# A change to a kernel

A Trainium2 kernel in raw Bass. Each change is traced through the code before it is run; then its result is given, and at the end why.

## The inputs

From the reference program:

~~~python
D_MODEL = 1024
BATCH = 1
SEQ = 512
DEPTH = 1
DEC_BATCH = 1
DEC_SEQ = 512
PAST_LEN = 128
RET_HEADS = 4
RET_DK = 128
RET_DV = 256
RET_CHUNK = 128
ATT_GROUPS = ((128, 1), (512, 4), (2048, 16))
ATT_HEADS_PER_GROUP = 8
ATT_HEADS = ATT_HEADS_PER_GROUP * len(ATT_GROUPS)
ATT_DH = 64
N_EXPERTS = 16
EC_CAPACITY_FACTOR = 2
EXPERT_HIDDEN = 2048
ROPE_THETA = 10000.0
EPS = 1e-6
N_BRANCHES = 2
RQ = RET_HEADS * RET_DK
RV = RET_HEADS * RET_DV
AQ = ATT_HEADS * ATT_DH
A_OUT = ATT_HEADS_PER_GROUP * ATT_DH
IN_COLS = 2 * RQ + 2 * RV + 3 * AQ + N_BRANCHES * D_MODEL
kernel_name = "hybrid_retention_dilated_attn_ec_moe_encoder"
_drawn_inputs = setup_inputs
def setup_inputs(seed: int = 0) -> dict:
    key = jax.random.key(seed)
    ks = jax.random.split(key, 20)
    f32 = jnp.float32
    def nrm(k, shape, scale):
        return jax.random.normal(k, shape, f32) * scale
    base_decay = jnp.log(1.0 - 2.0 ** (-5.0 - jnp.arange(RET_HEADS, dtype=f32)))
    return {
        "x_prompt": nrm(ks[0], (BATCH, SEQ, D_MODEL), 1.0),
        "x_sample": nrm(ks[1], (DEC_BATCH, DEC_SEQ, D_MODEL), 1.0),
        "norm_mix": 1.0 + nrm(ks[2], (DEPTH, D_MODEL), 0.02),
        "w_in": nrm(ks[3], (DEPTH, D_MODEL, IN_COLS), D_MODEL ** -0.5),
        "ret_log_decay_fwd": base_decay[None] * jnp.exp(nrm(ks[4], (DEPTH, RET_HEADS), 0.1)),
        "ret_log_decay_bwd": base_decay[None] * jnp.exp(nrm(ks[5], (DEPTH, RET_HEADS), 0.1)),
        "ret_norm": 1.0 + nrm(ks[6], (DEPTH, RV), 0.02),
        "w_ret_out": nrm(ks[7], (DEPTH, RV, D_MODEL), RV ** -0.5),
        "w_att_out": nrm(ks[8], (DEPTH, A_OUT, D_MODEL), A_OUT ** -0.5),
        "w_out": nrm(ks[9], (DEPTH, D_MODEL, D_MODEL), D_MODEL ** -0.5),
        "norm_ffn": 1.0 + nrm(ks[10], (DEPTH, D_MODEL), 0.02),
        "w_router": nrm(ks[11], (DEPTH, D_MODEL, N_EXPERTS), D_MODEL ** -0.5),
        "w_exp_gate": nrm(ks[12], (DEPTH, N_EXPERTS, D_MODEL, EXPERT_HIDDEN), D_MODEL ** -0.5),
        "w_exp_up": nrm(ks[13], (DEPTH, N_EXPERTS, D_MODEL, EXPERT_HIDDEN), D_MODEL ** -0.5),
        "w_exp_down": nrm(ks[14], (DEPTH, N_EXPERTS, EXPERT_HIDDEN, D_MODEL), EXPERT_HIDDEN ** -0.5),
        "norm_final": 1.0 + nrm(ks[15], (D_MODEL,), 0.02),
    }
def setup_inputs(seed=0):
    import zlib
    import numpy as np
    out = dict(_drawn_inputs(seed))
    spreads = {}
    factors = {'norm_mix': 3.18, 'ret_norm': 4.974, 'norm_ffn': 3.349, 'norm_final': 2.857}
    for name, (base, spread) in spreads.items():
        noise = np.random.default_rng([zlib.crc32(name.encode()), seed]).standard_normal(out[name].shape)
        drawn = base * np.exp(spread * noise) if base else spread * noise
        out[name] = __import__('jax').numpy.asarray(drawn.astype(out[name].dtype))
    for name, factor in factors.items():
        out[name] = (out[name] * factor).astype(out[name].dtype)
    return out
~~~

## The kernel

This version passes the check below. Parts that the changes do not touch are left out, as marked.

~~~python
from contextlib import ExitStack, contextmanager
import numpy as np
import concourse.bass as bass
from concourse import mybir
F32 = mybir.dt.float32
F32R = mybir.dt.float32r
BF16 = mybir.dt.bfloat16
F16 = mybir.dt.float16
U32 = mybir.dt.uint32
ALU = mybir.AluOpType
ACT = mybir.ActivationFunctionType
AXX = mybir.AxisListType.X
P = 128
D = 1024
KC = D // P
T = 512
NB = 2
NT = T // P
RH, RDK, RDV = 4, 128, 256
# ... lines 20 to 22 left out
CAP = 2 * T // NE
# ... lines 24 to 27 left out
NA, NBC, NC = 256, 384, 256
COLS = NC // P
UNIT = KC * NBC
HEADS_LOOP = RH - 1
PIECES = ((0, 3), (3, 6), (6, 8))
PER_HEAD = {"w": 6, "piece": 18, "proj": 24, "tr": 30, "sc": 20, "out": 6, "turn": 16, "rope": 16, "ret": 1,
            "score": 8, "step": 8, "link": 11}
PER_COL = {"w": 4, "piece": 4, "proj": 4 * COLS, "mix": COLS, "hi": COLS}
PER_BATCH = {"proj": 136, "mix": 8, "lo": 12}
HEAD_TILES = 96
# ... lines 38 to 44 stand in the diff
RAW_SLOTS, SPLIT_SLOTS = 8, 4
EARLY_SPLITS = 3
UNITS = NE * 24
START = 1
class Tally:
    def __init__(self, slots=1):
        self.slots, self.items, self.laps, self.k = slots, 0, 0, 0
    def n(self, more=0):
        return self.items + (self.k + more)
# ... lines 54 to 57 left out
    def lap(self):
# ... lines 59 to 75 left out
def head_schedule():
    order = "P S0 P D0 P P T0 S1 P U0 D1 P P T1 S2 P U1 D2 P P T2 S3 P U2 D3 P"
    tiles = [(u, i) for u in range(3) for i in range(NT)]
# ... lines 79 to 91 left out
    assert not tiles and not behind
    return out
def attention_schedule(tail):
    extra = {0: (("T", 3),), 1: (("U", 3),), 2: (("V",), ("G",)), 3: (("K", 0), ("K", 1)),
# ... lines 96 to 108 left out
def opening_schedule(follows):
    words = attention_schedule(False)
    if follows:
        with_tile = {0: (("H", 0), ("L", 1), ("N", 2), ("M", 3), ("H", 1)), 1: (("L", 2), ("N", 3), ("H", 2)),
# ... lines 113 to 120 stand in the diff
            out.extend(with_tile.get(n, ()))
            n += 1
# ... lines 123 to 129 stand in the diff
        out.extend(ahead[i:i + 1])
    out += [("D", 1, 0), *ahead[NT:NT + 1], ("M", 0), ("D", 1, 1), *ahead[NT + 1:], ("N", 0), ("M", 1), ("D", 1, 2), ("L", 0), ("N", 1), ("M", 2),
            ("D", 1, 3)]
    if last:
# ... lines 134 to 137 left out
FIRST_COLUMN = {(0, 0): (("T", 3),), (0, 1): (("U", 3), ("V",), ("G",)), (1, 0): (("K", 0), ("K", 1)),
# ... lines 139 to 148 left out
def hybrid_encoder(nc, x, w_a, w_b, w_c, w_ca, w_d, w_router, gain_c, gain_rows, decays, norm_final,
# ... lines 150 to 152 left out
    with ctx:
        base = 16512
        cursor = [base]
        def put(name, shape, dt, at=None):
# ... lines 157 to 162 left out
        ident, _, _ = put("ident", [P, P], F32)
        tables_at = cursor[0]
        rope_r, _, _ = put("rope_r", [P, NT, 2, RDK // 2], F32)
        rope_a, _, _ = put("rope_a", [P, RES, 2, DH // 2], F32)
        mask0, _, _ = put("mask0", [P, 7 * P], BF16)
        mask12, _, _ = put("mask12", [P, 2 * P], BF16)
        dist, _, _ = put("dist", [P, 2, 7 * P], F16)
        tables_end = cursor[0]
        gain, _, _ = put("gain", [P, KC], F32)
        decay_all, _, _ = put("decay_all", [P, RH, 2], F32)
        router, _, _ = put("router", [P, KC, NE], F32)
        small, small_at, _ = put("small", [P, 64], F32)
# ... lines 175 to 177 left out
        rstd = small[:, 8:12]
# ... lines 179 to 186 left out
        x_rstd = small[:, 60:64]
# ... lines 188 to 194 left out
        eps = small[:, 42:43]
        row_ms = small[:, 60:61]
        row_inv = small[:, 61:62]
        h_hi, h_at, _ = put("h_hi", [P, KC, T], F32R)
        h_lo, _, _ = put("h_lo", [P, KC, T], F32R)
        ret_t, ret_at, _ = put("ret_t", [P, KC, T], F32)
        att_t, att_at, _ = put("att_t", [P, HP, T], F32)
        xr, _, _ = put("xr", [P, NT, D], F32, at=h_at)
        gain_row, _, _ = put("gain_row", [P, D], F32, at=att_at)
        gain_ffn, _, _ = put("gain_ffn", [P, D], F32, at=att_at + 4 * D)
        w_at = cursor[0]
        w_raw = [put(f"w_raw{i}", [P, UNIT], F32)[0] for i in range(2)]
        w_hi = [put(f"w_hi{i}", [P, UNIT], F32R)[0] for i in range(2)]
        w_lo = [put(f"w_lo{i}", [P, UNIT], F32R)[0] for i in range(2)]
# ... lines 209 to 216 left out
        norm2_t, _, _ = put("norm2_t", [P, KC, P], F32, at=att_at)
        xt, _, _ = put("xt", [P, NT, D], F32, at=ret_at)
        r_lo, _, _ = put("r_lo", [P, KC, T], F32R, at=ret_at)
# ... lines 220 to 223 left out
        prob_t, prob_at, _ = put("prob_t", [P, 2, RES + 2, T], F32)
        rqk_t, _, _ = put("rqk_t", [P, 2, T], F32)
        v_r, _, _ = put("v_r", [P, NT, RDV], F32)
        swish, _, _ = put("swish", [P, NT, RDV], F32)
        rot1 = [put(f"rot1_{i}", [P, 256], F32)[0] for i in range(2)]
        rot2 = [put(f"rot2_{i}", [P, 256], F32)[0] for i in range(2)]
        v_next, _, _ = put("v_next", [P, NT - 1, P], F32)
        assert cursor[0] <= 229344, cursor[0]
        sd, _, sd_size = put("sd", [P, NT, T], F32, at=prob_at + 8192)
        decay, _, _ = put("decay", [P, 7 * P], F32, at=prob_at + 8192 + sd_size)
        cursor[0] = area
        gates, _, _ = put("gates", [P, 2, COLS, T], F32)
        a_hi, _, _ = put("a_hi", [P, HP, T], F32R)
        a_lo, _, _ = put("a_lo", [P, HP, T], F32R, at=att_at)
        r_hi, _, _ = put("r_hi", [P, KC, T], F32R)
        assert cursor[0] == prob_at + 8192
        mixed_hi, _, _ = put("mixed_hi", [P, KC, T], F32R)
        mixed_lo, _, _ = put("mixed_lo", [P, KC, T], F32R)
        assert cursor[0] <= 229344
        cursor[0] = area
        norm2, _, _ = put("norm2", [P, NT, D], F32)
        xr2, _, _ = put("xr2", [P, NT, D], F32)
        best, _, _ = put("best", [48, CAP], F32)
        best_at, _, _ = put("best_at", [48, CAP], U32)
        best_f, _, _ = put("best_f", [48, CAP], F32)
        assert cursor[0] <= area + 36864
        aff, _, _ = put("aff", [P, NT, NE], F32, at=prob_at + 8192 + 2 * 4 * KC * T)
        cursor[0] = w_at
        m_raw = [put(f"m_raw{i}", [P, MK, MN], F32)[0] for i in range(2)]
        m_gate, _, _ = put("m_gate", [P, NE], F32)
        m_index, _, _ = put("m_index", [P, NE], U32)
        gate_now, _, _ = put("gate_now", [P, 8], F32)
        index_get, _, _ = put("index_get", [P, 8], U32)
        index_add, _, _ = put("index_add", [P, 8], U32)
# ... lines 258 to 261 left out
        final_gain, _, _ = put("final_gain", [P, D], F32)
# ... lines 263 to 268 left out
        hid_hi, _, _ = put("hid_hi", [P, KC, P], F32R)
        hid_lo, _, _ = put("hid_lo", [P, KC, P], F32R)
# ... lines 271 to 280 left out
        xs, _, _ = put("xs", [P, D], F32)
        xs_hi, _, _ = put("xs_hi", [P, KC, P], F32R)
        xs_lo, _, _ = put("xs_lo", [P, KC, P], F32R)
        m_swish, _, _ = put("m_swish", [P, MN], F32)
        hid, _, _ = put("hid", [P, MN], F32)
        scaled, _, _ = put("scaled", [P, D], F32)
# ... lines 287 to 295 left out
        def sem(name):
            return ctx.enter_context(nc.semaphore(name))
# ... lines 298 to 302 left out
        s_wraw = [sem(f"weights_loaded{i}") for i in range(2)]
        s_whi = sem("weights_hi")
        s_wlo = [sem(f"weights_lo{i}") for i in range(2)]
# ... lines 306 to 308 left out
        s_tr_free = [sem(f"transposed_read{i}") for i in range(2)]
# ... lines 310 to 312 left out
        s_out_free = [sem(f"outputs_read{i}") for i in range(2)]
        s_gated = sem("outputs_gated")
        s_link = sem("vector_step_done")
# ... lines 316 to 321 stand in the diff
        s_bias = sem("half_mean_square_scaled")
        s_std = sem("deviation_ready")
        s_xn = sem("tile_normalised")
# ... lines 325 to 335 left out
        s_exp = sem("probabilities")
        s_prob = sem("probabilities_scaled")
        s_merged = sem("merged")
# ... lines 339 to 345 stand in the diff
        s_aff = sem("affinities")
        s_store_x = [sem(f"mixed_tokens_stored{i}") for i in range(NT)]
        s_store_n = [sem(f"normalised_tokens_stored{i}") for i in range(NT)]
# ... lines 349 to 351 left out
        s_mraw = [sem(f"expert_weights_loaded{i}") for i in range(RAW_SLOTS)]
# ... lines 353 to 362 left out
        s_gather = sem("tokens_gathered")
# ... lines 364 to 392 left out
        def all_read(eng, frees, t, but=0):
            done = Tally(2)
            done.items, done.laps, done.k = t.items, t.laps, t.k - but
            eng.wait_ge(frees[0], START + done.lap + done.slot)
            eng.wait_ge(frees[1], START + done.lap)
        def natural(i):
            return slice(i * P, (i + 1) * P)
        def head_rows(a):
            return slice(DH * a, DH * (a + 1))
# ... lines 402 to 404 left out
        def tile_read(eng, proj):
            eng.wait_ge(s_proj_free[proj.slot], START + proj.lap + 1)
# ... lines 407 to 415 left out
        def _(sp):
            sp.dma_start(ident[:, :], ident_c).then_inc(s_ident, 16)
            t = {"w": Tally(2)}
            w = t["w"]
            def load_unit(src, size):
                sp.wait_ge(s_wlo[w.slot], START + w.lap)
                sp.dma_start(w_raw[w.slot][:, 0:size], src).then_inc(s_wraw[w.slot], 16)
                w.k += 1
            def load_retention(h):
                for u in range(3):
                    load_unit(w_a[h, u], KC * NA)
# ... lines 427 to 441 stand in the diff
                load_retention(RH - 1)
                with rolled(sp, D // NC, t, {"w": 4}) as n:
                    load_unit(w_c[n, 0], KC * NC)
                    load_unit(w_c[n, 1], KC * NC)
                    load_unit(w_ca[n], HP * NC)
                    load_unit(w_c[n, 2], KC * NC)
                load_unit(w_d[0], KC * NC)
                load_unit(w_d[1], KC * NC)
                sp.wait_ge(s_proj, done + GATES_DONE)
                apart(sp, s_apart_sp)
                for i in range(NT):
                    sp.dma_start(xr[:, i, :], x_res[b, i]).then_inc(s_xr[i], 16)
                sp.wait_ge(s_proj, done + ATT_OUT_DONE)
                apart(sp, s_apart_sp)
                sp.dma_start(gain_ffn[:, :], gain_rows[1]).then_inc(s_gain2, 16)
                if b < NB - 1:
                    sp.dma_start(gain_row[:, :], gain_rows[0]).then_inc(s_gain, 16)
                load_unit(w_d[2], KC * NC)
                load_unit(w_d[3], KC * NC)
# ... lines 461 to 473 stand in the diff
                    .then_inc(s_mraw[raw.slot], 16)
                raw.k += 1
                unit.k += 1
# ... lines 477 to 483 left out
            def load_expert(e, last):
# ... lines 485 to 487 left out
                if not last:
# ... lines 489 to 493 left out
            with rolled(sp, NE - 1, mt, {"raw": 24, "unit": 24}) as e:
                load_expert(e, False)
            load_expert(NE - 1, True)
            sp.wait_ge(s_added, 16 * (NE - 1))
            for i in range(NB * NT):
                sp.dma_start(y_tile[i][:, :], y[P * i:P * (i + 1), :]).then_inc(s_y[i], 16)
            for i in range(NB * NT):
                sp.wait_ge(s_yout, i + 1)
                sp.dma_start(out[i // NT, i % NT], y_tile[i][:, :]).then_inc(s_stored[i % 2], 16)
            sp.wait_ge(s_rows_stored, 16)
        @block.gpsimd
        def _(pool):
            for each in primed:
                pool.sem_inc(each, START)
# ... lines 508 to 514 left out
            turn, mix, proj, w, piece = t["turn"], t["mix"], t["proj"], t["w"], t["piece"]
# ... lines 516 to 520 left out
            def split_piece(size, part):
                lo, hi = PIECES[part]
                cols = slice(size // 8 * lo, size // 8 * hi)
                piece.k += 1
                pool.wait_ge(s_whi, piece.n())
                apart(pool, s_apart_pool)
                ins = pool.tensor_tensor(w_lo[w.slot][:, cols], w_raw[w.slot][:, cols],
                                         w_hi[w.slot][:, cols].bitcast(F32), ALU.subtract)
                if hi == 8:
                    ins.then_inc(s_wlo[w.slot], 1)
                    w.k += 1
            def run(schedule, sizes=None):
                sizes = list(sizes) if sizes else None
                for what, *arg in schedule:
                    if what == "P":
                        if sizes is None or arg[0] == 0:
                            add_rotation()
                        proj.k += 1
                    if what == "W" and sizes is None:
                        piece.k += 1
                        if arg[0] == len(PIECES) - 1:
                            w.k += 1
                    elif what == "W":
                        split_piece(sizes[0], arg[0])
                        if arg[0] == len(PIECES) - 1:
                            sizes.pop(0)
            def opening_piece(part):
# ... lines 548 to 559 stand in the diff
            def seam_step(what, arg, b):
                if what == "D":
                    half, i = arg
                    if half == 0 and i < 2:
                        w.k += 1
                        piece.k += 1
                    if half == 1:
                        tile_read(pool, proj)
                        apart(pool, s_apart_pool)
                        pool.dma_start(y_res[b, i], xr2[:, i, :]).then_inc(s_store_x[i], 16)
                    proj.k += 1
                elif what == "F":
# ... lines 572 to 578 stand in the diff
                for what, *arg in opening_schedule(b > 0):
                    if what == "P":
                        run([(what, *arg)])
                    elif what == "W":
# ... lines 583 to 585 left out
                with rolled(pool, HEADS_LOOP, t, PER_HEAD):
                    run(head_schedule(), (KC * NA, KC * NA, KC * NBC))
# ... lines 588 to 590 left out
                piece.k += PER_COL["piece"] * (D // NC) + 1
# ... lines 592 to 602 left out
            for i in range(EARLY_SPLITS):
                pool.wait_ge(s_mhi, i + 1)
                pool.tensor_tensor(m_lo[i][:, :, :], m_raw[i][:, :, :], m_hi[i][:, :, :].bitcast(F32),
                                   ALU.subtract).then_inc(s_mlo, 1)
            all_stored(pool, NB)
            def gather(e, nth):
# ... lines 609 to 617 left out
                ).then_inc(s_gather, 16)
            def add(e, nth):
                pool.tensor_copy(index_add[:, 0:1], m_index[:, bass.ds(e, 1)]).then_inc(s_igot, 1)
                pool.wait_ge(s_igot, nth)
                pool.wait_ge(s_scaled, START + e + 1)
# ... lines 623 to 632 left out
            pool.wait_ge(s_gather, 16)
            gather(1, 1)
            with pool.Fori(0, NE - 2) as e:
                pool.wait_ge(s_mtr, e * 6 + 6)
                pool.wait_ge(s_gather, e * 16 + 32)
# ... lines 638 to 647 left out
            ).then_inc(s_gather, 16)
# ... lines 649 to 659 left out
        def _(pe):
            t = some("w", "proj", "tr", "sc", "out", "rope", "ret", "step")
            w, proj, tr, sc, outs = t["w"], t["proj"], t["tr"], t["sc"], t["out"]
            def project(cols, chunks, hi, lo, tokens, opening=None):
                sl = w.slot
                wh = w_hi[sl][:, 0:chunks * cols].rearrange("p (c n) -> p c n", c=chunks)
# ... lines 666 to 675 stand in the diff
                last.then_inc(s_proj, 1)
                proj.k += 1
            def project_out(half, i, mixed):
                pe.wait_ge(s_proj_free[proj.slot], START + proj.lap)
                blocks = [a[:, :].rearrange("p (k n) -> p k n", n=NC) for a in (d_hi, d_lo, last_hi, last_lo)]
                for c in range(KC):
# ... lines 682 to 688 left out
                    for n, (a, v) in enumerate(((mixed_hi, wh), (mixed_hi, wl), (mixed_lo, wh))):
                        for u, each in enumerate(v):
                            last = pe.matmul(ps_proj[:, proj.slot, 0:2 * NC] if half == 0 else
# ... lines 692 to 694 left out
                last.then_inc(s_proj, 1)
                proj.k += 1
            def project_turned(chunks, hi, lo, cc, ready=None):
                sl = w.slot
                wh = w_hi[sl][:, 0:chunks * NC].rearrange("p (c n) -> p c n", c=chunks)
                wl = w_lo[sl][:, 0:chunks * NC].rearrange("p (c n) -> p c n", c=chunks)
                pe.wait_ge(s_proj_free[proj.slot], START + proj.lap)
                for c in range(chunks):
                    if ready is not None and c in ready:
                        pe.wait_ge(s_lo, ready[c])
                    for n, (v, a) in enumerate(((wh, hi), (wl, hi), (wh, lo))):
                        last = pe.matmul(ps_proj[:, proj.slot, :], v[:, c, natural(cc)], a[:, c, :],
                                         start=c == n == 0, stop=c == chunks - 1 and n == 2)
                last.then_inc(s_proj, 1)
                proj.k += 1
            def unit_ready():
                pe.wait_ge(s_wlo[w.slot], START + w.lap + 1)
            def transposes(ins, rows=P, cols=P):
                pe.wait_ge(s_tr_free[tr.slot], START + tr.lap)
                if rows < P:
                    apart(pe, s_apart_pe)
                for j, a in enumerate(ins):
                    last = pe.transpose(ps_tr[0:cols, tr.slot, rows * j:rows * (j + 1)], a,
                                        ident[0:rows, 0:rows])
                last.then_inc(s_tr, 1)
                tr.k += 1
            def attention_step(what, arg):
# ... lines 722 to 736 left out
                elif what == "D":
# ... lines 738 to 741 left out
                    for g in (1, 2):
                        for a in range(2):
                            last = pe.matmul(ps_sc[:, a, P * (g - 1):P * g], qk_t[g][head_rows(a), 0, natural(r)],
                                             qk_t[g][head_rows(a), 1, natural(r)], start=True, stop=True)
                            if g == 2:
                                last.then_inc(s_sc, 1)
# ... lines 748 to 755 left out
                elif what == "V":
# ... lines 757 to 762 left out
                    for g in (1, 2):
                        for r in range(RES):
                            for a in range(2):
                                last = pe.matmul(ps_out[head_rows(a), a, natural(r)], v_a[g][:, r, head_rows(a)],
                                                 prob_t[:, a, RES + g - 1, natural(r)],
                                                 start=False, stop=g == 2 and r == RES - 1)
                                if g == 2 and r == RES - 1:
                                    last.then_inc(s_out, 1)
                                    outs.k += 1
            def retention_step(what, arg):
                ret = t["ret"]
                if what == "K":
# ... lines 775 to 777 left out
                    pe.wait_ge(s_sc_free[sc.slot], START + sc.lap)
# ... lines 779 to 781 left out
                elif what == "O":
# ... lines 783 to 786 left out
                    pe.wait_ge(s_out_free[outs.slot], START + outs.lap)
                    for j in range(NT):
                        last = pe.matmul(ps_out[:, outs.slot, 0:RDV], sd[:, j, natural(i)], v_r[:, j, :],
                                         start=j == 0, stop=j == NT - 1)
                    last.then_inc(s_out, 1)
# ... lines 792 to 798 left out
            turned, operand = {}, {}
            def seam_step(what, arg, b):
                i = arg[-1]
                if what == "D":
                    half = arg[0]
                    if i == 0:
                        for _ in range(2):
                            unit_ready()
                            w.k += 1
                    project_out(half, i, b * PER_BATCH["mix"])
                elif what == "H":
                    pe.wait_ge(s_xn, (b + 1) * NT + i + 1)
                    for half in range(2):
# ... lines 812 to 827 stand in the diff
                elif what == "B":
                    pe.wait_ge(s_aff, b * NT + i + 1)
                    transposes([aff[:, i, :]], cols=NE)
            def run(schedule, kind, b=None):
                for what, *arg in schedule:
                    if what == "P":
                        u, i = arg
                        opening = None
                        if kind == "open" and u == 0:
                            all_read(pe, s_tr_free, tr, but=tr.k - turned[i])
                            if i == 0:
                                opening = b
                        elif i == 0:
                            unit_ready()
                        project(NA if kind == "head" else NBC, KC, h_hi, h_lo, natural(i), opening)
# ... lines 843 to 884 left out
            for a in (best_f, best):
                pe.wait_ge(s_best, 1)
                pe.wait_ge(s_tr_free[tr.slot], START + tr.lap)
# ... lines 888 to 891 left out
            unit, slot, mtr, step = mt.values()
            def use(ps, hi, lo, chunk, first, last):
                pe.wait_ge(s_mlo, unit.n(1))
# ... lines 895 to 916 left out
            def expert_transposes(ins):
                for half in range(2):
                    if mtr.k >= 2:
                        pe.wait_ge(s_tlo, mtr.n(-1))
                    for j in range(4):
                        last = pe.transpose(ps_t[:, half, natural(j)], ins[:, natural(4 * half + j)],
                                            ident[:, :])
                    last.then_inc(s_mtr, 1)
# ... lines 925 to 928 left out
            def token_transposes(nth):
                pe.wait_ge(s_gather, nth)
# ... lines 931 to 963 left out
        def _(act):
# ... lines 965 to 967 left out
            def split_unit(size, part=None):
                lo, hi = (0, 8) if part is None else PIECES[part]
                cols = slice(size // 8 * lo, size // 8 * hi)
# ... lines 971 to 976 left out
            def split_out(n):
                act.wait_ge(s_wraw[w.slot], w.lap * 16 + 16)
                act.wait_ge(s_proj, START + began[0])
                act.activation(out_hi[n], shaped(w_raw[w.slot], n), ACT.Copy).then_inc(s_whi, 1)
# ... lines 981 to 984 left out
            def projected(dst, src):
                act.wait_ge(s_proj, START + proj.n(1))
# ... lines 987 to 993 left out
            def attention_step(what, arg, tail, opening=0):
                score = t["score"]
                if what == "R":
# ... lines 997 to 1001 left out
                    act.activation(dst[:, :, P * i:P * (i + 1)],
                                   ps_tr[:, tr.slot, 0:2 * P].rearrange("p (a n) -> p a n", a=2),
                                   ACT.Copy).then_inc(s_tr_free[tr.slot], 1)
# ... lines 1005 to 1007 left out
                elif what == "D":
                    sc.k += 2
                    for a in range(2):
                        act.wait_ge(s_sm, START + score.n(1))
# ... lines 1012 to 1014 left out
                elif what == "T":
                    r = arg[0]
                    if r == 0:
                        act.wait_ge(s_out, START + outs.n())
                    for a in range(2):
                        act.wait_ge(s_tr, tr.n(1))
                        act.activation(prob_t[:, a, 0:RES, natural(r)],
                                       ps_tr[:, tr.slot, :].rearrange("p (a n) -> p a n", a=RES),
                                       ACT.Copy).then_inc(s_tr_free[tr.slot], 1)
# ... lines 1024 to 1026 left out
                elif what == "V":
                    outs.k += 2
                    if tail:
                        all_read(act, s_proj_free, proj)
                        act.wait_ge(s_out, START + outs.n())
                        act.activation(v_a[0][:, 0:NT - 1, :], v_next[:, :, :], ACT.Copy)
            def retention_step(what, arg):
# ... lines 1034 to 1041 left out
                elif what == "O":
# ... lines 1043 to 1047 left out
                    if i == NT - 1:
                        act.wait_ge(s_rvar, ret.n(1))
                        act.activation(ret_rstd, ret_inv, ACT.Sqrt).then_inc(s_rrstd, 1)
# ... lines 1051 to 1055 left out
            def seam_step(what, arg, b):
                i = arg[-1]
                if what == "X":
# ... lines 1059 to 1062 left out
                    act.wait_ge(s_eps, 1)
                    act.wait_ge(s_xms, (b + 1) * NT + i + 1)
                    act.activation(x_ms[:, i:i + 1], x_ms[:, i:i + 1], ACT.Sqrt, bias=eps, scale=1.0 / D)\
                        .then_inc(s_xstd, 1)
                elif what == "D":
# ... lines 1068 to 1073 left out
                    cols = slice(T * half, T * (half + 1))
                    sums = half_ms if half == 0 else ms
                    act.activation(norm2[:, NORM2_PLACE[i], cols], xr2[:, i, cols], ACT.Square,
                                   accum_out=sums[:, i:i + 1]).then_inc(s_ms, 1)
                    proj.k += 1
                    if half == 1:
                        act.wait_ge(s_bias, b * NT + i + 1)
                        act.wait_ge(s_ms, (2 * b + 1) * NT + i + 1)
                        act.activation(ms[:, i:i + 1], ms[:, i:i + 1], ACT.Sqrt, bias=half_bias[:, i:i + 1],
# ... lines 1083 to 1093 stand in the diff
                        all_read(act, s_proj_free, proj)
                    for half in range(2):
                        act.wait_ge(s_tr, tr.n(1))
                        operand_hi(h_hi[:, 4 * half:4 * half + 4, natural(i)],
                                   ps_tr[:, tr.slot, :].rearrange("p (c n) -> p c n", c=4))
                        tr.k += 1
                elif what == "N":
# ... lines 1101 to 1103 left out
                    act.activation(norm2_t[:, 0:4, :], ps_tr[:, tr.slot, :].rearrange("p (c n) -> p c n", c=4),
                                   ACT.Copy).then_inc(s_tr_free[tr.slot], 1)
# ... lines 1106 to 1112 left out
            def run(schedule, kind, sizes, tail=False, b=None):
                sizes = list(sizes)
                for what, *arg in schedule:
# ... lines 1116 to 1121 left out
                    elif what == "P":
# ... lines 1123 to 1125 left out
                        if kind != "head":
                            t["turn"].k += 1
                            if (u, i) == (0, 0) and not tail:
                                act.wait_ge(s_out, START + outs.n())
# ... lines 1130 to 1139 left out
                            projected((v_r if u == 1 else swish)[:, i, :], ps_proj[:, proj.slot, 0:NA])
                        proj.k += 1
                    elif what in "RSDTUV":
                        attention_step(what, arg, tail, b if kind == "open" else 0)
# ... lines 1144 to 1149 stand in the diff
                run(opening_schedule(b > 0), "open", (bb, bb, a), b=b)
                if b == 0:
                    act.wait_ge(s_tables, 16 * n_tables)
                with rolled(act, HEADS_LOOP, t, PER_HEAD):
# ... lines 1154 to 1156 left out
                def mixed_his(first):
                    for cc in range(COLS):
                        act.wait_ge(s_merged, START + t["mix"].n(1))
# ... lines 1160 to 1200 left out
                def next_column(n, last=None):
                    for what, u, cc in column_schedule(False):
# ... lines 1203 to 1206 left out
                        if u < 2:
                            act.wait_ge(s_proj, START + proj.n(1))
# ... lines 1209 to 1222 left out
            raw, slot, unit, done, mtr, step = mt.values()
            def split_units(n=4):
                for _ in range(n):
                    act.wait_ge(s_mraw[raw.slot], raw.lap * 16 + 16)
                    if unit.k >= SPLIT_SLOTS:
                        act.wait_ge(s_used, unit.n(1 - SPLIT_SLOTS))
# ... lines 1229 to 1326 left out
        def _(dve):
# ... lines 1328 to 1334 left out
            def split_unit(size, part=None):
                lo, hi = (0, 8) if part is None else PIECES[part]
                cols = slice(size // 8 * lo, size // 8 * hi)
                dve.wait_ge(s_whi, t["piece"].n(1))
                ins = dve.tensor_tensor(w_lo[w.slot][:, cols], w_raw[w.slot][:, cols],
# ... lines 1340 to 1376 left out
            def attention_step(what, arg, att_head):
# ... lines 1378 to 1380 left out
                elif what == "S":
                    dve.wait_ge(s_tr, tr.n())
                    dve.wait_ge(s_sm, START + score.n())
# ... lines 1384 to 1393 left out
                elif what == "D":
                    dve.wait_ge(s_tr, tr.n())
                    for a in range(2):
# ... lines 1397 to 1405 left out
                        dve.tensor_scalar(shift[:, a:a + 1], top[:, 2 * a:2 * a + 1], top[:, 2 * a + 1:2 * a + 2],
                                          -DH ** -0.5, ALU.max, ALU.mult).then_inc(s_sm, 1)
# ... lines 1408 to 1412 left out
                elif what == "U":
                    r = arg[0]
                    if r == 0:
                        dve.wait_ge(s_out, START + outs.n())
                    dve.wait_ge(s_tr, tr.n(1))
                    dve.tensor_copy(prob_t[:, :, RES:RES + 2, natural(r)],
                                    ps_tr[:, tr.slot, :].rearrange("p (a g n) -> p a g n", a=2, g=2))\
                        .then_inc(s_tr_free[tr.slot], 1)
                    tr.k += 1
                elif what == "V":
                    for a in range(2):
                        dve.wait_ge(s_out, START + outs.n(1))
# ... lines 1425 to 1427 left out
            def retention_step(what, arg, ret_head):
                ret = t["ret"]
                if what == "G":
# ... lines 1431 to 1433 left out
                    dve.scalar_tensor_tensor(decay[:, :], dist[:, 0, :], decay_cur[:, 0:1], decay[:, :],
                                             ALU.mult, ALU.add).then_inc(s_dexp, 1)
                elif what == "K":
# ... lines 1437 to 1440 left out
                    at = P * (NT - 1 - j)
# ... lines 1442 to 1445 left out
                elif what == "O":
# ... lines 1447 to 1449 left out
                    dve.wait_ge(s_out, START + outs.n(1))
                    dve.tensor_tensor(swish[:, i, :], ps_out[:, outs.slot, 0:RDV], swish[:, i, :],
                                      ALU.mult).then_inc(s_gated, 1)
                    outs.k += 1
                    if i == NT - 1:
                        all_read(dve, s_out_free, outs)
                        inverse(ret_inv, ret_ms, RDV).then_inc(s_rvar, 1)
                        dve.wait_ge(s_rrstd, ret.n(1))
                        for k in range(NT):
                            last = dve.tensor_scalar(swish[:, k, :], swish[:, k, :], ret_rstd[:, k:k + 1],
                                                     None, ALU.mult)
                        last.then_inc(s_rn, 1)
                elif what == "A":
                    c = arg[0]
                    dve.wait_ge(s_tr, tr.n(1))
                    dve.tensor_copy(ret_t[:, ret_head * 2 + c, :], ps_tr[:, tr.slot, :])\
                        .then_inc(s_tr_free[tr.slot], 1)
# ... lines 1467 to 1469 left out
            def seam_step(what, arg, b):
                i = arg[-1]
                if what == "X":
# ... lines 1473 to 1478 stand in the diff
                elif what == "D":
                    half = arg[0]
                    cols = slice(T * half, T * (half + 1))
# ... lines 1482 to 1487 left out
                    else:
                        dve.wait_ge(s_ms, 2 * b * NT + i + 1)
                        dve.tensor_scalar(half_bias[:, i:i + 1], half_ms[:, i:i + 1], 1.0 / D, EPS,
                                          ALU.mult, ALU.add).then_inc(s_bias, 1)
                    dve.wait_ge(s_proj, START + proj.n(1))
                    dve.tensor_tensor(xr2[:, i, cols], ps_proj[:, proj.slot, :], xr[:, i, cols], ALU.add)\
                        .then_inc(s_proj_free[proj.slot], 1)
# ... lines 1495 to 1501 stand in the diff
                        dve.wait_ge(s_tr, tr.n(1))
                        blk = (slice(None), slice(4 * half, 4 * half + 4), natural(i))
                        operand_lo(h_lo[blk], ps_tr[:, tr.slot, :].rearrange("p (c n) -> p c n", c=4),
                                   h_hi[blk]).then_inc(s_tr_free[tr.slot], 1)
                        tr.k += 1
                elif what == "M":
                    if i == 0:
# ... lines 1509 to 1516 stand in the diff
                    dve.tensor_copy(norm2_t[:, 4:8, :],
                                    ps_tr[:, tr.slot, :].rearrange("p (c n) -> p c n", c=4))\
                        .then_inc(s_tr_free[tr.slot], 1)
# ... lines 1520 to 1523 left out
                elif what == "E":
                    dve.wait_ge(s_raff, b * NT + i + 1)
                    then(dve.reciprocal(soft_sum[:, i:i + 1], soft_sum[:, i:i + 1]))
                    dve.tensor_scalar(aff[:, i, :], aff[:, i, :], soft_sum[:, i:i + 1], None, ALU.mult)\
                        .then_inc(s_aff, 1)
                elif what == "B":
                    dve.wait_ge(s_tr, tr.n(1))
                    dve.tensor_copy(aff_pad[0][32:32 + NE, :].rearrange("n (q r) -> n r q", r=RES)[:, i, :],
                                    ps_tr[0:NE, tr.slot, 0:P]).then_inc(s_tr_free[tr.slot], 1)
                    tr.k += 1
            def run(schedule, kind, sizes, att_head, ret_head, b=None):
                sizes = list(sizes) if sizes else None
                for what, *arg in schedule:
                    if what in "XFHMNLEB" and kind == "open":
                        seam_step(what, arg, b - 1)
                    elif what == "W" and kind == "head":
                        t["piece"].k += 1
# ... lines 1541 to 1561 left out
            def operand_lo(dst, src, hi, scale=None):
                dve.wait_ge(s_hi, t["hi"].n(1))
                if scale is None:
                    ins = dve.tensor_tensor(dst, src, hi.bitcast(F32), ALU.subtract)
                else:
                    ins = dve.scalar_tensor_tensor(dst, src, scale, hi.bitcast(F32), ALU.mult, ALU.subtract)
# ... lines 1568 to 1570 left out
            dve.memset(eps, EPS).then_inc(s_eps, 1)
            a, bb = KC * NA, KC * NBC
            for b in range(NB):
# ... lines 1574 to 1584 left out
                def gated(u, cc):
                    dve.wait_ge(s_proj, START + proj.n(1))
                    dve.wait_ge(s_proj_free[proj.slot], START + proj.lap)
# ... lines 1588 to 1636 left out
            for r in range(CAP // 8):
# ... lines 1638 to 1640 left out
                ins = dve.max_index(best_at[:, eight], best[:, eight], left[:, :])
                if r < CAP // 8 - 1:
                    ins = dve.match_replace(rest[:, :], best[:, eight], left[:, :], -1.0)
# ... lines 1644 to 1658 left out
            raw, slot, unit, done, mtr, step = mt.values()
# ... lines 1660 to 1675 left out
            def part(a, half):
# ... lines 1677 to 1787 left out
def units(w):
    n, rows, cols = w.shape
    return np.ascontiguousarray(w.reshape(n, rows // P, P, cols).transpose(0, 2, 1, 3).reshape(n, P, -1))
def kernel(**inputs):
# ... lines 1792 to 1799 left out
    def cols(m, at, n):
# ... lines 1801 to 1804 left out
    w_b = units(np.stack([np.concatenate([cols(m, 512 * grp + P * h, P) for m in (xq, xk, xv)], axis=1)
# ... lines 1806 to 1812 left out
    gain_rows = np.ascontiguousarray(np.stack([np.broadcast_to(a[n].reshape(D), (P, D))
# ... lines 1814 to 1820 left out
    ins = {
# ... lines 1822 to 1829 left out
    ins = {f"in_{n}": v for n, v in ins.items()}
# ... lines 1831 to 1840 left out
~~~

## The check

Each version is built for the chip and then run in the instruction-level simulator with its race detector on. The run must end, and the outputs must be finite and agree with the reference within bounds. A version can fail by a data race, a semaphore race, a deadlock, NaN or inf, wrong values, a read of memory that it has not written, or a refusal by the build. The simulator fills memory that was never written with NaN and refuses most reads of bytes that still belong to an earlier tile.

## Change 1, to the kernel above

~~~diff
--- before.py
+++ after.py
@@ -38,7 +38,9 @@
 GATES_DONE = HEAD_TILES + (4 * (D // NC) - 2) * COLS
 ATT_OUT_DONE = GATES_DONE + COLS
 COLUMNS_DONE = ATT_OUT_DONE + COLS
-OPENING = ((0, 5), (5, 8))
+OPENING = ((0, 3), (3, 5), (5, 8))
+OPENING_ENGINE = ("pool", "dve", "pool")
+FIRST_LOAD = 5
 NORM2_PLACE = (0, 3, 1, 2)
 MK = 2
 MN = 1024
@@ -113,8 +115,8 @@
                      2: (("L", 3), ("H", 3)), 3: (("E", 0), ("E", 1)),
                      4: (("E", 2), ("E", 3), ("B", 0), ("B", 1)), 5: (("B", 2), ("B", 3))}
     else:
-        with_tile = {0: (("X", 0), ("F", 0), ("X", 1), ("H", 0), ("F", 1), ("X", 2), ("H", 1)),
-                     1: (("X", 3), ("H", 2)), 2: (("H", 3),)}
+        with_tile = {0: (("X", 0), ("F", 0), ("F", 1), ("H", 0), ("F", 2), ("X", 1), ("X", 2), ("X", 3)),
+                     1: (("H", 1),), 2: (("H", 2),), 3: (("H", 3),)}
     out, n = [], 0
     for word in words:
         if word[0] == "P":
@@ -123,7 +125,7 @@
         out.append(word)
     return out
 def closing_schedule(last):
-    ahead = () if last else (("X", 0), ("X", 1), ("X", 2), ("X", 3), ("F", 0), ("F", 1))
+    ahead = () if last else (("X", 0), ("X", 1), ("X", 2), ("X", 3), ("F", 0), ("F", 1), ("F", 2))
     out = []
     for i in range(NT):
         out.append(("D", 0, i))
@@ -316,6 +318,7 @@
         s_gain = sem("gain_row_loaded")
         s_gain2 = sem("second_gain_row_loaded")
         s_eps = sem("epsilon_ready")
+        s_warm = sem("roots_table_loaded")
         s_xms = sem("token_mean_square_ready")
         s_xstd = sem("token_deviation_ready")
         s_ms = sem("mean_square_ready")
@@ -339,7 +342,8 @@
         s_gate = sem("first_gates_ready")
         s_mixed = sem("mixed_operand_ready")
         s_n2 = sem("router_tile_normalised")
-        s_fpiece = sem("first_unit_piece_split")
+        s_wfirst = sem("first_unit_part_loaded")
+        s_fpiece = [sem(f"first_unit_piece_split{i}") for i in range(len(OPENING) - 1)]
         s_logit = sem("logits_done")
         s_max = sem("logits_maximum")
         s_raff = sem("router_exponentials")
@@ -427,15 +431,24 @@
             def load_attention(h):
                 for u in range(3):
                     load_unit(w_b[h, u], KC * NBC)
-            def load_tokens(b):
-                for i in range(NT):
+            def load_tokens(b, tiles):
+                for i in tiles:
                     sp.dma_start(xt[:, i, :], x_res[b, i]).then_inc(s_x[i], 16)
-                    if b == 0 and i == 1:
-                        sp.dma_start(gain_row[:, :], gain_rows[0]).then_inc(s_gain, 16)
-            load_tokens(0)
+            def load_first_unit():
+                sp.wait_ge(s_wlo[w.slot], START + w.lap)
+                part = FIRST_LOAD * NBC
+                sp.dma_start(w_raw[w.slot][:, 0:part], w_b[0, 0][:, 0:part]).then_inc(s_wfirst, 16)
+                sp.dma_start(w_raw[w.slot][:, part:KC * NBC], w_b[0, 0][:, part:KC * NBC]).then_inc(s_wraw[w.slot], 16)
+                w.k += 1
+            load_tokens(0, range(1))
+            sp.dma_start(gain_row[:, :], gain_rows[0]).then_inc(s_gain, 16)
             for b in range(NB):
                 done = START + b * PER_BATCH["proj"]
-                load_attention(0)
+                load_first_unit()
+                if b == 0:
+                    load_tokens(0, range(1, NT))
+                load_unit(w_b[0, 1], KC * NBC)
+                load_unit(w_b[0, 2], KC * NBC)
                 with rolled(sp, HEADS_LOOP, t, {"w": 6}) as h:
                     load_retention(h)
                     load_attention(h + 1)
@@ -461,13 +474,15 @@
                 if b < NB - 1:
                     sp.wait_ge(s_proj, done + COLUMNS_DONE)
                     apart(sp, s_apart_sp)
-                    load_tokens(b + 1)
+                    load_tokens(b + 1, range(NT))
             sp.wait_ge(s_proj, START + NB * PER_BATCH["proj"])
             sp.dma_start(final_gain[:, :], norm_final).then_inc(s_final_gain, 16)
             mt = {"raw": Tally(RAW_SLOTS), "unit": Tally()}
             def load_expert_unit(src):
                 raw, unit = mt["raw"], mt["unit"]
                 if unit.k >= RAW_SLOTS:
+                    if unit.k == RAW_SLOTS:
+                        sp.wait_ge(s_gather, 16)
                     sp.wait_ge(s_mlo, unit.n(1 - RAW_SLOTS))
                     apart(sp, s_apart_sp)
                 sp.dma_start(m_raw[raw.slot][:, :, :], src.rearrange("(c p) n -> p c n", p=P))\
@@ -548,12 +563,14 @@
                 lo, hi = OPENING[part]
                 cols = slice(NBC * lo, NBC * hi)
                 piece.k += 1
+                if OPENING_ENGINE[part] != "pool":
+                    return
                 pool.wait_ge(s_whi, piece.n())
                 apart(pool, s_apart_pool)
                 ins = pool.tensor_tensor(w_lo[w.slot][:, cols], w_raw[w.slot][:, cols],
                                          w_hi[w.slot][:, cols].bitcast(F32), ALU.subtract)
-                if part == 0:
-                    ins.then_inc(s_fpiece, 1)
+                if part < len(OPENING) - 1:
+                    ins.then_inc(s_fpiece[part], 1)
                 else:
                     ins.then_inc(s_wlo[w.slot], 1)
                     w.k += 1
@@ -572,7 +589,7 @@
                     opening_piece(arg[0])
                 elif what == "M":
                     i = arg[0]
-                    pool.wait_ge(s_n2, b * NT + i + 1)
+                    pool.wait_ge(s_n2, 2 * (b * NT + i + 1))
                     apart(pool, s_apart_pool)
                     pool.dma_start(normed_res[b, i], norm2[:, NORM2_PLACE[i], :]).then_inc(s_store_n[i], 16)
             for b in range(NB):
@@ -666,10 +683,11 @@
                 wl = w_lo[sl][:, 0:chunks * cols].rearrange("p (c n) -> p c n", c=chunks)
                 pe.wait_ge(s_proj_free[proj.slot], START + proj.lap)
                 for c in range(chunks):
-                    if opening is not None and c == 0:
-                        pe.wait_ge(s_fpiece, opening + 1)
-                    elif opening is not None and c == OPENING[1][0]:
-                        unit_ready()
+                    for k, (at, _) in enumerate(OPENING):
+                        if opening is not None and c == at and k < len(OPENING) - 1:
+                            pe.wait_ge(s_fpiece[k], opening + 1)
+                        elif opening is not None and c == at:
+                            unit_ready()
                     for n, (a, v) in enumerate(((hi, wh), (hi, wl), (lo, wh))):
                         last = pe.matmul(ps_proj[:, proj.slot, 0:cols], a[:, c, tokens], v[:, c, :],
                                          start=c == n == 0, stop=c == chunks - 1 and n == 2)
@@ -812,16 +830,17 @@
                         transposes([xt[:, i, natural(4 * half + j)] for j in range(4)])
                     turned[i] = tr.k
                 elif what == "N":
-                    pe.wait_ge(s_n2, b * NT + i + 1)
                     for half in range(2):
+                        pe.wait_ge(s_n2, 2 * (b * NT + i) + half + 1)
                         transposes([norm2[:, NORM2_PLACE[i], natural(4 * half + j)] for j in range(4)])
                     operand[i] = tr.k
                 elif what == "L":
-                    all_read(pe, s_tr_free, tr, but=tr.k - operand[i])
                     if i == 0:
                         all_read(pe, s_sc_free, sc)
                         all_read(pe, s_out_free, outs)
                     for c in range(KC):
+                        if c % 4 == 0:
+                            all_read(pe, s_tr_free, tr, but=tr.k - operand[i] + 1 - c // 4)
                         last = pe.matmul(logits[i], norm2_t[:, c, :], router[:, c, :],
                                          start=c == 0, stop=c == KC - 1)
                     last.then_inc(s_logit, 1)
@@ -1083,11 +1102,14 @@
                                        scale=1.0 / D).then_inc(s_std, 1)
                 elif what == "F":
                     lo, hi = OPENING[i]
-                    act.wait_ge(s_wraw[w.slot], w.lap * 16 + 16)
+                    if hi <= FIRST_LOAD:
+                        act.wait_ge(s_wfirst, 16 * (b + 2))
+                    else:
+                        act.wait_ge(s_wraw[w.slot], w.lap * 16 + 16)
                     act.wait_ge(s_proj, START + began[0])
                     act.activation(w_hi[w.slot][:, NBC * lo:NBC * hi], w_raw[w.slot][:, NBC * lo:NBC * hi], ACT.Copy)\
                         .then_inc(s_whi, 1)
-                    if i == 1:
+                    if i == len(OPENING) - 1:
                         w.k += 1
                 elif what == "H":
                     if i == 0:
@@ -1144,6 +1166,8 @@
                     elif what in "GKOA":
                         retention_step(what, arg)
                 assert not sizes
+            act.wait_ge(s_eps, 1)
+            act.activation(x_rstd[:, 0:1], eps, ACT.Sqrt).then_inc(s_warm, 1)
             for b in range(NB):
                 began[0] = proj.n()
                 a, bb, c = KC * NA, KC * NBC, KC * NC
@@ -1473,6 +1497,7 @@
                     dve.wait_ge(s_xstd, (b + 1) * NT + i + 1)
                     if i == 0:
                         dve.wait_ge(s_gain, 16 * (b + 2))
+                        dve.wait_ge(s_warm, 1)
                     then(dve.reciprocal(x_rstd[:, i:i + 1], x_ms[:, i:i + 1]))
                     dve.scalar_tensor_tensor(xt[:, i, :], xt[:, i, :], x_rstd[:, i:i + 1], gain_row[:, :],
                                              ALU.mult, ALU.mult).then_inc(s_xn, 1)
@@ -1495,7 +1520,12 @@
                     proj.k += 1
                 elif what == "F":
                     t["piece"].k += 1
-                    if i == 1:
+                    if OPENING_ENGINE[i] == "dve":
+                        cols = slice(NBC * OPENING[i][0], NBC * OPENING[i][1])
+                        dve.wait_ge(s_whi, t["piece"].n())
+                        dve.tensor_tensor(w_lo[w.slot][:, cols], w_raw[w.slot][:, cols],
+                                          w_hi[w.slot][:, cols].bitcast(F32), ALU.subtract).then_inc(s_fpiece[i], 1)
+                    if i == len(OPENING) - 1:
                         w.k += 1
                 elif what == "H":
                     for half in range(2):
@@ -1509,8 +1539,10 @@
                         dve.wait_ge(s_gain2, 16 * (b + 1))
                     dve.wait_ge(s_std, b * NT + i + 1)
                     then(dve.reciprocal(rstd[:, i:i + 1], ms[:, i:i + 1]))
-                    dve.scalar_tensor_tensor(norm2[:, NORM2_PLACE[i], :], xr2[:, i, :], rstd[:, i:i + 1],
-                                             gain_ffn[:, :], ALU.mult, ALU.mult).then_inc(s_n2, 1)
+                    for half in range(2):
+                        cols = slice(T * half, T * (half + 1))
+                        dve.scalar_tensor_tensor(norm2[:, NORM2_PLACE[i], cols], xr2[:, i, cols], rstd[:, i:i + 1],
+                                                 gain_ffn[:, cols], ALU.mult, ALU.mult).then_inc(s_n2, 1)
                 elif what == "N":
                     tr.k += 1
                     dve.wait_ge(s_tr, tr.n(1))
~~~

### Trace

1. The hunks in order.
 - `OPENING` goes from two to three parts: chunks 0–3, 3–5, 5–8. `OPENING_ENGINE` gives the low-half subtract of part 1 to the vector engine. `FIRST_LOAD = 5`.
 - `opening_schedule` and `closing_schedule` are reordered and gain `("F", 2)`.
 - New `s_warm` and `s_wfirst`; `s_fpiece` becomes a list of two.
 - SP: `load_tokens(b, tiles)`, `load_first_unit` (two DMAs into `w_raw[w.slot]`), new order of token and weight loads, and a wait on `s_gather` when `unit.k == RAW_SLOTS`.
 - Pool: `opening_piece` returns early for part 1; the `M` store waits for `2 * (...)`.
 - PE: `project` waits per part, `N` waits per half, `L` waits per half of `norm2_t`.
 - ACT: `F` waits on `s_wfirst` or `s_wraw`; a Sqrt warm-up writes `x_rstd[:, 0:1]`.
 - DVE: wait on `s_warm`; `F` part 1 subtracts into `w_lo`; `M` is in two halves.

2. Schedules. For batch 0 the words at tile 0 are X0, F0, F1, H0, F2, X1, X2, X3, then H1, H2, H3 before tiles 1, 2, 3. For the seam, `ahead` has seven words: indices 0..3 are X0..X3, `ahead[NT:NT+1]` is F0, and `ahead[NT+1:]` is F1, F2. Every word appears once, so no part is dropped.

3. Do the piece counts agree? ACT increments `s_whi` once per F, three in all. Pool does `piece.k += 1` before its early return, and DVE does it for every F. Pool part 0 waits for 1, DVE part 1 for 2, Pool part 2 for 3, in batch 0. Each engine advances `w.k` at part 2 only, so all parts use the same slot. Counts close.

4. First-unit load. `.then_inc(s_wfirst, 16)` covers chunks 0–5, and `s_wraw` covers 5–8. ACT parts 0 and 1 have `hi` 3 and 5, so both wait `16 * (b + 2)`; with b = -1 that is 16, and at the seam with b = 0 it is 32. Part 2 has `hi` 8 and waits on `s_wraw` at `w.lap * 16 + 16`. Each part reads only landed bytes. One increment of 16 per lap on each semaphore keeps the counts unshared.

5. PE part waits. At c = 0 the wait is `s_fpiece[0] >= opening + 1`, at c = 3 `s_fpiece[1]`, and at c = 5 `k` is 2 and `unit_ready()` runs. `s_fpiece[0]` comes from Pool and `s_fpiece[1]` from DVE, one increment per batch. PE therefore reads each `w_lo` part only after its writer; later tiles follow in PE order.

6. Who may overwrite `w_raw[0]`, now that two engines read it for the low halves? SP's only guard in `load_unit` is `sp.wait_ge(s_wlo[w.slot], START + w.lap)`. Batch 0: unit 0 is slot 0 lap 0, unit 1 is slot 1 lap 0, unit 2 (`w_b[0, 2]`) is slot 0 lap 1. Unit 2 waits `s_wlo[0] >= 2`, where START supplies 1 and one increment supplies the other.
 - That increment is on Pool's part 2, `ins.then_inc(s_wlo[w.slot], 1)`. Pool's part 0 precedes it, while part 1 returns at `if OPENING_ENGINE[part] != "pool": return`.
 - DVE's part 1 reads `w_raw[w.slot][:, cols]`, columns 1152 to 1920, and signals only `s_fpiece[1]`. In the printed code that semaphore is waited on by PE alone.
 - The unit 2 DMA writes columns 0 to 3072 of the same buffer, so the addresses overlap.

7. Does an indirect chain order DVE's part 1 before Pool's part 2? Pool's part 2 waits `s_whi` 3, from ACT's F2. In batch 0, ACT runs F1, H0, F2. H0 needs the transposes, which need `s_xn`, which DVE raises in X0, before its F1. The two halves of H0 use the two transpose slots, whose first laps are primed, so DVE's H0 is not required. `operand_hi` is left out, so this batch alone is not wholly settled.

8. The seam settles it. For b = 0 the order is D(1,1), F1, F2, N0. On ACT, F1 and F2 are adjacent, with waits on `s_wfirst`, `s_wraw` and `s_proj` only. Before its F2, Pool has waited in D(1,1) on `s_proj_free` and in M0 on `s_n2`, both raised by DVE before its F1. Pool then waits on `s_whi` and increments `s_wlo[0]`.
 - SP has issued 3 + 18 + 3 + 16 + 4 = 44 units, so the first unit of batch 1 is slot 0 lap 22. Its unit 46 is slot 0 lap 23, guarded by `s_wlo[0] >= START + 23`, which Pool's F2 supplies. Unit 45's guard is `s_wlo[1]`, from an earlier unit.
 - No edge leads from DVE's F1 to that DMA. The Trainium skill's architecture page says engines synchronize only through semaphores and that unsynced access to the same memory is a real hazard. The read and the overwrite are unordered.

9. Would timing hide it? Part 1 is 768 columns on DVE and Pool's part 2 is 1152 columns, so in a typical run DVE finishes first and the values stay right. A typical duration is not an order, and the race detector asks for an order.

10. Remaining places. `M` raises `s_n2` twice per tile, and Pool's `2 * (b * NT + i + 1)` covers both halves before the DMA. PE's `N` waits 2(bNT + i) + half + 1, so each transposed half is written. `L` at c = 0 uses `but` one larger, covering ACT's half; at c = 4 it covers DVE's half too.

11. Warm-up. ACT waits `s_eps`, writes `x_rstd[:, 0:1]`, and raises `s_warm`. DVE waits on it before its reciprocal into the same column, so the two writes are ordered.

12. `sp.wait_ge(s_gather, 16)` needs the first gather, which follows routing. Pool's three early splits need only loaded slots 0–2, below `RAW_SLOTS` = 8. The printed lines show no cycle, though `load_expert` is partly left out.

13. Forecast. Counts, waits on landed weights and legality hold up. What does not is DVE's read of `w_raw` in part 1: Pool's `s_wlo` increment no longer speaks for every reader, and SP's reload of the slot is ordered after Pool's reads but not after DVE's. This is unordered on every schedule, so a data race is the expected first failure. The remaining doubt is whether the detector sees it when timing is benign.

Verdict before the run: it fails with a data race (chance of passing: 14 in 100).

### Result

The version failed with a data race.

~~~text
RaceCondition: Single-core race (core 0)
WRITE(w_raw0_68) without proper synchronization with prior op READ(w_raw0_68) which is DVE instruction #5, but this WRITE is only synchronized with DVE instructions through #4. The current op is SDMA packets on HWDGE queue of SP (qSPDynamicHW) engines 0,1,2,3,4,5,6,7,8,9,10,11,12,13,14,15 (#9 on engine 0).
Prior Instruction I-9567 : DVE TensorTensor wait:S[weights_hi]>=2 out=[dt.float32r@w_lo0_72_set+1152:[[3072, 128], [1, 768]]] in=[dt.float32@w_raw0_68_set+1152:[[3072, 128], [1, 768]], dt.float32@w_hi0_70_set+1152:[[3072, 128], [1, 768]]] op=AluOpType.subtract  update:S[first_unit_piece_split1]++1
Current Instruction I-165 :  SP DMACopy wait:S[weights_lo0]>=2 out=[dt.float32@w_raw0_68_set:[[3072, 128], [1, 3072]]] in=[dt.float32@in_w_b_set+786432:[[3072, 128], [1, 3072]]] queue=qSPDynamicHW mode=Copy oob_is_err=True cce_op=AluOpType.bypass single_packet=False ant_dge_precooked=True  update:S[weights_loaded0]+=16
~~~

## Trying a fix

Step 6 names this fault, step 8 its lack of order: I-9567, DVE instruction #5, reads `w_raw0` columns 1152 to 1920; I-165 on SP reloads them after `weights_lo0` >= 2. Pool must wait for `s_fpiece[1]` before part 2, so `s_wlo` covers both readers in each batch.

~~~diff
--- before.py
+++ after.py
@@ -560,4 +560,5 @@
                         if arg[0] == len(PIECES) - 1:
                             sizes.pop(0)
+            parts_elsewhere = [0] * len(OPENING)
             def opening_piece(part):
                 lo, hi = OPENING[part]
@@ -565,5 +566,10 @@
                 piece.k += 1
                 if OPENING_ENGINE[part] != "pool":
+                    parts_elsewhere[part] += 1
                     return
+                if part == len(OPENING) - 1:
+                    for k, engine in enumerate(OPENING_ENGINE):
+                        if engine != "pool":
+                            pool.wait_ge(s_fpiece[k], parts_elsewhere[k])
                 pool.wait_ge(s_whi, piece.n())
                 apart(pool, s_apart_pool)
~~~

Pool's last part now follows DVE's read, so the `s_wlo` increment orders SP's reload after both readers. The new wait counts 1, then 2, matching one DVE increment per batch; DVE's part 1 needs ACT's split but no later Pool work, so no cycle shows. No increment or buffer changes. The remaining risk is a fault at the seam, or in the gather wait, that this early race hid. Chance of passing: 77 in 100.

The patched version passed the check.

The run confirms that Pool's wait on `s_fpiece` orders SP's reload behind both readers in both batches, and that the new waits end; the patched version was not run on a chip. It cures the fault and keeps the split. It gives up the overlap of DVE's part 1 with Pool's part 2. The word "must" above is too strict: a wait by SP on `s_fpiece[1]` before that reload would also order it after DVE's read. The change's other hunks passed together with it, none tested alone.

## Why change 1 failed

The deciding rule comes from the code: the one semaphore that SP waits on before a reload has to speak for every reader of the slot. In the kernel before the change Pool did both parts, so its last increment covered the first. A chip has the same missing order: the Trainium skill's architecture page says engines meet only through semaphores and calls unsynced access a real hazard. Corruption there was not run.

The trace in hindsight. Step 6 decided it. Step 4 has one slip: "One increment of 16 per lap on each semaphore"; `s_wfirst` rises once per batch, for unit 0 at lap 0 and unit 44 at lap 22, and its wait `16 * (b + 2)` fits that. Step 1 has another: `closing_schedule` is not reordered, it only gains `("F", 2)`. Step 7 left batch 0 open because `operand_hi` is left out; the message settles that batch 0 already has the race. Step 13's doubt, whether the detector would see the race, is settled too. Step 12 rested partly on left-out lines of `load_expert`; the patched version keeps that wait and completes. The failing run stopped before the seam of step 8; the patched version ran through it.

To carry over. When part of a buffer's reading moves to another engine, check that the buffer's reload is still ordered after that engine's read, through the semaphore that already guards it or through another wait, and not only after the engine that signals last.
